# A change to a kernel

A Trainium2 kernel in raw Bass. Each change is traced through the code before it is run; then its result is given, and at the end why.

## The inputs

From the reference program:

~~~python
D_MODEL = 1024
BATCH = 1
SEQ = 512
DEPTH = 1
CHUNK = 64
Q_BLOCK = 128
EPS = 1e-6
GLA_HEADS = 4
GLA_DK = D_MODEL // 2 // GLA_HEADS
GLA_DV = D_MODEL // GLA_HEADS
GLA_GATE_RANK = 16
GLA_GATE_TEMP = 16.0
DSA_HEADS = 8
DSA_HEAD_DIM = 128
IDX_HEADS = 8
IDX_DIM = 64
TOPK_MAX = 256
N_GROUPS = 4
EXPERTS_PER_GROUP = 8
N_EXPERTS = N_GROUPS * EXPERTS_PER_GROUP
TOP_K_EXPERTS = 2
EXPERT_HIDDEN = D_MODEL // 2
GLA_QK_W = GLA_HEADS * GLA_DK
GLA_V_W = GLA_HEADS * GLA_DV
DSA_W = DSA_HEADS * DSA_HEAD_DIM
IN_SPLITS = (GLA_QK_W, GLA_QK_W, GLA_V_W, GLA_GATE_RANK, GLA_V_W,
             DSA_W, DSA_W, DSA_W, IDX_HEADS * IDX_DIM, IDX_DIM, IDX_HEADS,
             D_MODEL, D_MODEL)
IN_WIDTH = sum(IN_SPLITS)
kernel_name = "hybrid_gla_dsa_hiermoe_block"
_drawn_inputs = setup_inputs
def setup_inputs(seed: int = 0) -> dict:
    key = jax.random.key(seed)
    ks = jax.random.split(key, 24)
    f32 = jnp.float32
    L, D, F = DEPTH, D_MODEL, EXPERT_HIDDEN
    def nrm(k, shape, scale):
        return jax.random.normal(k, shape, f32) * scale
    return {
        "x": nrm(ks[0], (BATCH, SEQ, D), 1.0),
        "norm1_g": 1.0 + nrm(ks[1], (L, D), 0.05),
        "w_in": nrm(ks[2], (L, D, IN_WIDTH), D ** -0.5),
        "gla_w_a2": nrm(ks[3], (L, GLA_GATE_RANK, GLA_QK_W), GLA_GATE_RANK ** -0.5),
        "gla_b_a": nrm(ks[4], (L, GLA_QK_W), 0.02),
        "gla_norm_g": 1.0 + nrm(ks[5], (L, GLA_DV), 0.05),
        "dsa_q_norm_g": 1.0 + nrm(ks[6], (L, DSA_HEAD_DIM), 0.05),
        "dsa_k_norm_g": 1.0 + nrm(ks[7], (L, DSA_HEAD_DIM), 0.05),
        "idx_k_ln_g": 1.0 + nrm(ks[8], (L, IDX_DIM), 0.05),
        "idx_k_ln_b": nrm(ks[9], (L, IDX_DIM), 0.02),
        "w_branch_gla": nrm(ks[10], (L, GLA_V_W, D), GLA_V_W ** -0.5),
        "w_branch_dsa": nrm(ks[11], (L, DSA_W, D), DSA_W ** -0.5),
        "w_out": nrm(ks[12], (L, D, D), D ** -0.5),
        "norm2_g": 1.0 + nrm(ks[13], (L, D), 0.05),
        "w_router_group": nrm(ks[14], (L, D, N_GROUPS), D ** -0.5),
        "b_router_group": nrm(ks[15], (L, N_GROUPS), 0.01),
        "w_router_expert": nrm(ks[16], (L, D, N_EXPERTS), D ** -0.5),
        "b_router_expert": nrm(ks[17], (L, N_EXPERTS), 0.01),
        "w_exp_gate": nrm(ks[18], (L, N_EXPERTS, D, F), D ** -0.5),
        "w_exp_up": nrm(ks[19], (L, N_EXPERTS, D, F), D ** -0.5),
        "w_exp_down": nrm(ks[20], (L, N_EXPERTS, F, D), F ** -0.5),
    }
def setup_inputs(seed=0):
    import zlib
    import numpy as np
    out = dict(_drawn_inputs(seed))
    spreads = {}
    factors = {'gla_b_a': 5.175,
     'dsa_q_norm_g': 3.841,
     'dsa_k_norm_g': 3.947,
     'idx_k_ln_b': 3.817,
     'b_router_group': 31.508,
     'b_router_expert': 5.509}
    for name, (base, spread) in spreads.items():
        noise = np.random.default_rng([zlib.crc32(name.encode()), seed]).standard_normal(out[name].shape)
        drawn = base * np.exp(spread * noise) if base else spread * noise
        out[name] = __import__('jax').numpy.asarray(drawn.astype(out[name].dtype))
    for name, factor in factors.items():
        out[name] = (out[name] * factor).astype(out[name].dtype)
    return out
~~~

## The kernel

This version passes the check below. Parts that the changes do not touch are left out, as marked.

~~~python
from contextlib import ExitStack
import numpy as np
import concourse.bass as bass
from concourse import mybir
ALU = mybir.AluOpType
ACT = mybir.ActivationFunctionType
F32 = mybir.dt.float32
F32R = mybir.dt.float32r
BF16 = mybir.dt.bfloat16
I32 = mybir.dt.int32
U32 = mybir.dt.uint32
AX = mybir.AxisListType.X
P = 128
CHUNK = 64
# ... lines 15 to 19 left out
WIDE = 64
NEG = -1.0e30
TAKEN = -3.0e38
PIECE = 4096
class Steps:
# ... lines 25 to 30 left out
    def settle(self, n=None):
        self.eng.wait_ge(self.sem, self.base + (self.n if n is None else n))
def encoder_block(nc, x, norm1_g, w_in, gla_w_a2, gla_b_a, gla_norm_g, dsa_q_norm_g, dsa_k_norm_g,
# ... lines 34 to 36 left out
    _, S, D = x.shape
# ... lines 38 to 43 left out
    ID = idx_k_ln_g.shape[1]
    G = w_router_group.shape[2]
    NE = w_router_expert.shape[2]
    EPG = NE // G
    F = w_exp_gate.shape[3]
    IH = (w_in.shape[2] - (2 * GH * DK + 2 * D + RANK + 3 * D + ID + 2 * D)) // (ID + 1)
    TOPK = min(TOPK_MAX, S // 4)
    T = S // P
    K = D // P
    NCH = S // CHUNK
    BLK = 512
    HALF = F // 2
# ... lines 56 to 63 left out
    PAIRS_E = NE // 2
    MAX_TILES = (S - 1) // SLOTS + 1
    xd = x[0].rearrange("(t p) d -> p t d", p=P)
    outd = out[0].rearrange("(t p) d -> p t d", p=P)
# ... lines 68 to 71 left out
    x2_rows = nc.dram_tensor("x2_rows", (S, D), F32).ap()
# ... lines 73 to 76 left out
    wdd = w_exp_down[0].rearrange("e (h p c) d -> e p h c d", h=2, c=2)
    with ExitStack() as ctx:
# ... lines 79 to 100 left out
        bank = [ctx.enter_context(nc.psum_tensor(f"bank{i}", [P, 512], F32)) for i in range(8)]
        def piece(i, n=1, words=None, off=0):
            return arena[:, i * PIECE + off:i * PIECE + off + (words or n * PIECE - off)]
        def piece_r(i, words=PIECE, off=0):
# ... lines 105 to 128 left out
        x2 = piece(10).rearrange("p (t d) -> p t d", t=T)
# ... lines 130 to 160 left out
        R = len(ring)
# ... lines 162 to 164 left out
        def wdn_half(e, h):
            return second_halves[e] if h == 1 and e < 2 else wdn[e % 3][:, h]
        def both_of(e):
            i, j = ring[2 * e % R], ring[(2 * e + 1) % R]
            a, b = min(i, j), max(i, j)
            both = arena[:, a * PIECE:(b + 1) * PIECE].rearrange("p (q w) -> p q w", w=PIECE)[:, ::(b - a), :]
            return both.rearrange("p q (k f) -> p q k f", k=K), int(i > j)
        def product_bank(e):
            return bank[{1: 6, NE - 1: 4}.get(e, 0)]
        def y_bank(e):
            return bank[{1: 3, NE - 1: 7}.get(e, 1)]
        def gate_half(e):
            return product_bank(e)[:, both_of(e)[1] * HALF:(both_of(e)[1] + 1) * HALF]
        def up_half(e):
            return product_bank(e)[:, (1 - both_of(e)[1]) * HALF:(2 - both_of(e)[1]) * HALF]
# ... lines 180 to 182 left out
        y_hi = [[piece_r(i, 512, at + 512 * hf) for hf in range(2)] for i, at in y_places]
        y_lo = [[piece_r(i, 512, at + 1024 + 512 * hf) for hf in range(2)] for i, at in y_places]
        pick = [piece_r(11, 512, at) for at in (3584, 1024)]
        m_pick = [piece_r(0, 512, 512 * hf) for hf in range(2)]
        m_scratch = piece(0, words=D, off=1024)
        rsg = m2(1024, 2 * TOP_E * T * NE).rearrange("p (k t v e) -> p k t v e", k=TOP_E, t=T, v=2)
        ident = sb("ident", [P, P])
        before = sb("before", [P, P], BF16)
# ... lines 191 to 193 left out
        eps = sb("eps", [P, 1])
        no_token = sb("no_token", [P, MORE, 2], I32)
        bias = [bias0, sb("bias1", [P, 2 * P]), bias2, sb("bias3", [P, 4 * P])]
        in_slot = bias[3][:, :].rearrange("p (t k r) -> p t k r", t=T, k=TOP_E)
# ... lines 198 to 204 stand in the diff
        lngb = sb("lngb", [ID, 2])
        wi = sb("wi", [P, T, IH])
        ms = sb("ms", [P, T])
        rs = sb("rs", [P, T])
# ... lines 209 to 224 left out
        slot_no = sb("slot_no", [P, WIDE])
# ... lines 226 to 246 left out
        idx_pair = sb("idx_pair", [P, PAIRS_E], I32)
        tok_pair = sb("tok_pair", [P, 2, PAIRS_E])
        row_more = sb("row_more", [P, 2], I32)
        tok_more = sb("tok_more", [P, 2])
        names = """setup_done g1_loaded wsm_loaded small_loaded ms_ready xn_ready xT_ready hT_hi_ready hT_lo_ready
# ... lines 252 to 254 left out
            qk_rms_ready qk_ready bias_ready a_ready a_abs a_exp la_ready suf_ready kd_ready kdec_ready
            ind_ready decay_ready kv_ready state_ready o_ready o_normed oT_ready AT_ready logit_ready
            lmax_ready prob_ready probn_ready pT_ready pT_evicted av_done BT_ready AT_used f_free f_ready mix_ready
            x_again low_mix_used x_out_ready x2_ready h2_ms x2_stored x2T_ps x2T_ready lg_ps lg_taken exps_in exps_out
# ... lines 259 to 265 stand in the diff
        wout_lo_ready = [sem(f"wout_lo_ready{i}") for i in range(2)]
        acc_free = [sem(f"acc_free{i}") for i in range(2)]
        x_loaded = [sem(f"x_loaded{i}") for i in range(T)]
        w_loaded = [sem(f"w_loaded{i}") for i in range(8)]
        wgu_loaded = [sem(f"wgu_loaded{i}") for i in range(R)]
        wdn_loaded = [sem(f"wdn_loaded{i}") for i in range(3)]
# ... lines 272 to 274 left out
        N_IQ, N_GQ, N_GK, N_GV, N_GR, N_Q, N_DV, N_SA, N_END = [
# ... lines 276 to 278 left out
        def pair_places(pair):
            b, second = divmod(pair, 2)
            if b in (B_GK, B_GV + 1, B_GR + 1):
                return 2 * 3 + second, 2 * 4 + second
            if b == B_DV:
                return 2 * 10 + 1 - second, 2 * 8 + 1 - second
            if pair == 2 * B_SA:
                return 2 * 5 + 1, 2 * 8
            return 2 * 1 + second, 2 * 2 + second
        def quarter(kind, q):
            at = pair_places(q // 2)[kind == w_hi]
            i, off = at // 2, at % 2 * PAIR
            return (piece(i, words=PAIR, off=off) if kind == w_raw else piece_r(i, PAIR, off)).rearrange(
# ... lines 292 to 305 left out
        split_behind = list(loads_behind)
# ... lines 307 to 309 left out
        ADMITTED = slice(P, S)
        def split_through(n):
            upto = n
            while upto < min(n + 4, Q_END - 1) and split_behind[upto + 1] <= n:
                upto += 1
            return upto
        SETUP_EPS, SETUP_WSM, SETUP_IDENT, SETUP_ALL, SETUP_TOKENS = 1, 2, 3, 4, 5
# ... lines 317 to 326 stand in the diff
        def wdn_loads(e):
            return 16 * (e // 3 + 3)
        def combined_in(e):
# ... lines 330 to 339 stand in the diff
        UNITS = H * T
        SMALL_DMAS = 9
        def first_rows_T(k):
            return bank[2 + k % 6][:, k // 6 * P:(k // 6 + 1) * P]
# ... lines 344 to 352 left out
        def _(sp):
# ... lines 354 to 359 left out
            with nc.allow_non_contiguous_dma(reason="a few narrow columns, once"):
# ... lines 361 to 363 left out
            with nc.allow_non_contiguous_dma(reason="a few narrow columns, once"):
# ... lines 365 to 402 left out
            for hf in range(2):
                sp.dma_start(wout_sb[hf], woutd[:, :, hf * BLK:(hf + 1) * BLK]).then_inc(s["wout_loaded"], 16)
# ... lines 405 to 409 left out
            def load_down(e):
                sp.dma_start(wdn[e % 3], wdd[e]).then_inc(wdn_loaded[e % 3], 16)
            def load_down_half(e, h, c=slice(0, 2)):
                sp.dma_start(wdn_half(e, h)[:, c, :], wdd[e][:, h, c, :]).then_inc(wdn_loaded[e % 3], 16)
# ... lines 414 to 421 left out
            sp.dma_start(x2, xd).then_inc(s["x_again"], 16)
            CHUNKS = slice(0, K), slice(0, K // 2), slice(K // 2, K)
            def load(u, ks=CHUNKS[0]):
# ... lines 425 to 428 left out
                sp.dma_start(w_place[u % R][:, ks, :], src[u // 2][:, ks, :]).then_inc(wgu_loaded[u % R], 16)
            def load_both(e, ks, u):
                sp.dma_start(w_place[2 * e % R][:, ks, :], wgd[e][:, ks, :]).then_inc(wgu_loaded[u % R], 16)
                sp.dma_start(w_place[(2 * e + 1) % R][:, ks, :], wud[e][:, ks, :]).then_inc(wgu_loaded[u % R], 16)
# ... lines 433 to 459 left out
            sp.wait_ge(s["gu_ready"], 1)
# ... lines 461 to 463 left out
            load(R + 2, CHUNKS[1])
            load(R + 3, CHUNKS[1])
            sp.wait_ge(s["gu_ready"], 2)
            load(R + 2, CHUNKS[2])
            load(R + 3, CHUNKS[2])
            for e in range(4, NE - 1):
                if e > 4:
                    sp.wait_ge(s["gu_ready"], e - 2)
# ... lines 472 to 478 left out
                if e == 4:
                    sp.wait_ge(s["y_ready"], 1)
                    load_down_half(3, 0)
                if e < NE - 2:
                    sp.wait_ge(s["y_ready"], e - 2)
                    if e == 4:
                        load_down_half(4, 0)
                    else:
                        load_down(e)
# ... lines 488 to 496 stand in the diff
                sp.wait_ge(s["y_ready"], NE)
                with sp.Fori(0, n_more) as t:
                    e = sp.value_load(own_i[0:1, bass.ds(t, 1)], min_val=0, max_val=NE - 1)
                    sp.wait_ge(s["y_ready"], t + NE)
                    sp.dma_start(w_place[0], expert(wgd, e)).then_inc(s["m_w"], 16)
# ... lines 502 to 510 stand in the diff
        @block.tensor
        def _(pe):
            mm, tr = nc.tensor.matmul, nc.tensor.transpose
# ... lines 514 to 516 left out
            def feature_pass(n, i):
# ... lines 518 to 523 left out
                cols = ADMITTED if n < N_GQ else slice(0, S)
                for k in range(K):
                    last = mm(bank[n % 2][:, cols], w[:, k, :], h[:, k, cols],
# ... lines 527 to 532 left out
            def token_tile(n):
                begin(n)
                b, t = divmod(n, 4)
# ... lines 536 to 602 left out
            def index_logits(u):
                i, h = u // IH + 1, u % IH
                n, half = (i + 1) * P, slice(h % 2 * ID, h % 2 * ID + ID)
# ... lines 606 to 620 left out
            for n in range(N_GV, N_GR):
# ... lines 622 to 628 left out
                elif t < T:
# ... lines 630 to 635 left out
                    mm(bank[3][:, :], suffix[:, :], g_log, start=True, stop=True).then_inc(s["suf_ready"], 1)
# ... lines 637 to 644 left out
            def mean_square(j):
# ... lines 646 to 649 left out
                mm(bank[2][:, :], mean_m[:, :], sq_lo[j % 2], start=False, stop=True).then_inc(s["qk_ms_ready"], 1)
            def pair_kv(t, two):
# ... lines 652 to 658 left out
                for h in (2 * two, 2 * two + 1):
                    for c in range(2):
                        rows = slice(c * CHUNK, (c + 1) * CHUNK)
# ... lines 662 to 665 left out
            def pair_out(t):
# ... lines 667 to 669 left out
                for h in range(GH):
                    for c in range(2):
                        rows = slice(c * CHUNK, (c + 1) * CHUNK)
# ... lines 673 to 810 left out
            PASSES = (HIGH, LOW_MIX, LOW_W), (LOW_MIX, LOW_W, HIGH)
            def out_pass(n, i, ks):
                hf, t = divmod(n, T)
                m, w = ((mix_hi, wout_hi[hf]), (mix_lo, wout_hi[hf]), (mix_hi, wout_lo[hf]))[i]
                first, last_one = i == PASSES[hf][0], i == PASSES[hf][-1]
# ... lines 816 to 853 left out
            def first_rows(t, ks=range(K)):
# ... lines 855 to 858 left out
                if t == 0:
                    pe.wait_ge(s["x2_ready"], 2 * T if K - 1 in ks else T + 1)
# ... lines 861 to 876 left out
            for j in range(T):
                last = mm(bank[3][:, 0:NE], ones_b[:, :], mask_b[:, j, :],
# ... lines 879 to 884 left out
            def slot_scales():
                pe.wait_ge(s["rsg_ready"], 1)
                for t in range(T):
                    for k in range(TOP_E):
                        for half in range(2):
                            last = mm(bank[2][half * WIDE:(half + 1) * WIDE, 0:2 * NE], in_slot[:, t, k, :],
# ... lines 891 to 893 left out
            def gather_transposes(b, done, ks=range(K)):
                for k in ks:
                    last = tr(bank[4 + k // 4 * 3][:, k % 4 * P:(k % 4 + 1) * P],
# ... lines 897 to 918 stand in the diff
                                  halves[k // 2][:, k % 2, hf * 512:(hf + 1) * 512], start=(k == 0), stop=(k == F // P - 1))
                last.then_inc(done, 1)
            def combine_tile(onto, picked, hi, lo, t, done):
                mm(onto, picked[:, t * P:(t + 1) * P], hi, start=True, stop=False)
                mm(onto, picked[:, t * P:(t + 1) * P], lo, start=False, stop=True).then_inc(done, 1)
            def combine(tiles):
                for c in tiles:
                    p, j = divmod(c, TILES)
                    hf, t = divmod(j, T)
                    if t == 0:
                        pe.wait_ge(s["pick_ready"], 2 * p + hf + 1)
                        pe.wait_ge(s["y_lo_ready"], 4 * p + 4 if hf else 4 * p + 3)
# ... lines 931 to 963 stand in the diff
                gather_transposes(p % 2, s["xg_T"], ks)
            def transposes_of(e):
                pe.wait_ge(s["hid_ready"], e + 1)
                hidden_transposes(s["hidT_ps"])
            def down_of(e):
                pe.wait_ge(s["hidT_ready"], e + 1)
# ... lines 970 to 976 stand in the diff
            for e in range(2):
# ... lines 978 to 1000 stand in the diff
                    pe.wait_ge(s["m_w"], t * 48 + 48)
                    pe.wait_ge(s["he_ready"], t + (NE + 1))
                    gate_up(bank[0], both_of(0)[0], 0, s["gu_ready"])
                    pe.wait_ge(s["hid_ready"], t + (NE + 1))
                    hidden_transposes(s["hidT_ps"])
                    pe.wait_ge(s["hidT_ready"], t + (NE + 1))
                    down(bank[1], [wdn[0][:, h] for h in range(2)], 0, s["y_ready"])
                    pe.wait_ge(s["y_lo_ready"], t * 2 + (2 * NE + 2))
                    pe.wait_ge(s["m_pick"], t * 2 + 2)
                    for j in range(TILES):
                        hf, i = divmod(j, T)
                        if j >= 3:
# ... lines 1013 to 1019 stand in the diff
            act.wait_ge(s["setup_done"], SETUP_EPS)
            A(orr[:, 0:1], eps[:, 0:1], ACT.Sqrt)
            def square_rows(i, t):
# ... lines 1023 to 1025 left out
            def root_rows(i, t):
                act.wait_ge(s["ms_ready"], i + 1)
                A(ms[:, t:t + 1], ms[:, t:t + 1], ACT.Sqrt, bias=eps[:, 0:1]).then_inc(s["rs_ready"], 1)
            for i, t in enumerate((*LATER, 0)):
                square_rows(i, t)
                root_rows(i, t)
            done = [1]
            def split_hi(upto):
                while done[0] <= min(upto, Q_END - 1):
                    q = done[0]
# ... lines 1036 to 1038 left out
                    A(quarter(w_hi, q), quarter(w_raw, q), ACT.Copy).then_inc(s["whi_ready"], 1)
                    done[0] += 1
# ... lines 1041 to 1050 left out
            A(wsm_hi, wsm, ACT.Copy).then_inc(s["wsm_hi_ready"], 1)
# ... lines 1052 to 1059 left out
            for c in range(4):
# ... lines 1061 to 1063 left out
                A(qiT[:, c, ADMITTED], bank[n % 2][:, ADMITTED], ACT.Copy).then_inc(acc_free[n % 2], 1)
# ... lines 1065 to 1067 left out
                if c == 3:
                    act.wait_ge(s["ki_norm_step"], KI_VAR)
                    A(ki_raw[0:ID, :], bank[6][0:ID, :], ACT.Sqrt, bias=eps[0:ID, 0:1]).then_inc(s["ki_std_ready"], 1)
            def evict_tokens(n, first, dst, func=ACT.Copy):
                half, t = divmod(n - first, T)
                act.wait_ge(s["acc_ready"], n + 1)
                A(dst[:, t, half * BLK:(half + 1) * BLK], bank[n % 2][:, :], func).then_inc(acc_free[n % 2], 1)
# ... lines 1075 to 1088 left out
            def gate_log(t):
                act.wait_ge(s["a_abs"], t + 1)
                A(g_log, g_abs, ACT.Exp).then_inc(s["act_s"], 1)
                act.wait_ge(s["act_s"], t + 1)
                A(g_abs, g_log, ACT.Ln, bias=one[:, 0:1]).then_inc(s["a_exp"], 1)
# ... lines 1094 to 1110 left out
            def root(j):
# ... lines 1112 to 1114 left out
                A(rms[j % 2], bank[2][:, :], ACT.Sqrt, bias=eps[:, 0:1]).then_inc(s["qk_rms_ready"], 1)
            def evict_out(t, hf):
                act.wait_ge(s["oT_ready"], 2 * t + hf + 1)
                A(AT[:, 4 * hf:4 * hf + 4, t * P:(t + 1) * P],
                  bank[7][:, :].rearrange("p (k t) -> p k t", k=4), ACT.Copy).then_inc(s["AT_ready"], 1)
            for j in range(2 * H):
# ... lines 1121 to 1127 left out
                A(sq_hi[j % 2], sq[j % 2], ACT.Copy).then_inc(s["qk_sq_ready"], 1)
# ... lines 1129 to 1133 left out
                if r == 2:
# ... lines 1135 to 1138 left out
                    last.then_inc(s["act_s"], 1)
                    act.wait_ge(s["act_s"], T + t + 1)
                    A(ors[:, t, :], oms[:, t, :], ACT.Sqrt, bias=eps[:, 0:1]).then_inc(s["ors_ready"], 1)
# ... lines 1142 to 1155 left out
            def hi_of(dst, src, k, done_):
                A(dst[:, k], src[:, k], ACT.Copy).then_inc(s[done_], 1)
# ... lines 1158 to 1163 left out
            def evict_probT(u):
# ... lines 1165 to 1168 left out
                A(probT[u % 2][:, 0:n], bank[4 + u % 2][:, 0:n], ACT.Copy).then_inc(s["pT_evicted"], 1)
            def evict_head(h):
                act.wait_ge(s["av_done"], T * (h + 1))
                A(BT[:, h, :], bank[6 + h % 2][:, :], ACT.Copy).then_inc(s["BT_ready"], 1)
# ... lines 1173 to 1203 left out
            rows = x2_rows.rearrange("(t p) d -> p t d", p=P)
# ... lines 1205 to 1210 left out
            def root_of_x2(t):
                act.wait_ge(s["h2_ms"], T + t + 2)
                A(ms[:, t:t + 1], ms[:, t:t + 1], ACT.Sqrt, bias=ms_first[:, t:t + 1]).then_inc(s["h2_rs"], 1)
            def evict_x2T(t, hf):
                act.wait_ge(s["x2T_ps"], T * hf + t + 1)
                A(x2T[:, 4 * hf:4 * hf + 4, t * P:(t + 1) * P],
                  bank[hf][:, :].rearrange("p (k t) -> p k t", k=4), ACT.Copy).then_inc(s["x2T_ready"], 1)
# ... lines 1218 to 1220 left out
            A(ms_first[:, :], ms_first[:, :], ACT.Identity, bias=eps[:, 0:1]).then_inc(s["h2_ms"], 1)
            act.dma_start(rows[:, :, 0:BLK], x2[:, :, 0:BLK]).then_inc(s["x2_stored"], 16)
            for t in range(T):
                evict_x2T(t, 0)
            for t in range(T):
                act.wait_ge(s["x2_ready"], T + t + 1)
                evict_x2T(t, 1)
                act.dma_start(rows[:, t, BLK:D], x2[:, t, BLK:D]).then_inc(s["x2_stored"], 16)
# ... lines 1229 to 1233 left out
            def high_parts(onto, b, q, done):
                for hf in range(2):
                    half = (hf + q) % 2
                    rows = slice(half * WIDE, (half + 1) * WIDE)
                    A(y_hi[b][hf][rows, :], onto[rows, :], ACT.Copy).then_inc(done, 1)
            act.wait_ge(s["slot_sc_ready"], 1)
# ... lines 1240 to 1258 stand in the diff
                with act.Fori(0, n_more) as t:
                    act.wait_ge(s["m_xg"], t * 16 + 16)
                    A(m_scratch[0:WIDE, :], xg[0][0:WIDE, :], ACT.Square, scale=float(D) ** -0.5,
                      accum_out=m_ms[0:WIDE, :]).then_inc(s["m_sq"], 1)
                    act.wait_ge(s["m_sq"], t + 1)
                    A(m_ms[0:WIDE, :], m_ms[0:WIDE, :], ACT.Sqrt, bias=eps[0:WIDE, 0:1]).then_inc(s["m_root"], 1)
                    act.wait_ge(s["gu_ready"], t + (NE + 1))
                    act.wait_ge(s["m_rs"], t * 3 + 3)
                    A(silu_g, gate_half(0), ACT.Silu, scale=m_sc[:, 0:1]).then_inc(s["silu_ready"], 1)
                    act.wait_ge(s["hidT_ps"], t + (NE + 1))
                    A(hidT, bank[5][:, 0:HALF].rearrange("p (c h s) -> p c h s", c=2, h=2), ACT.Copy)\
# ... lines 1270 to 1283 stand in the diff
            st = Steps(dve, s["dve_s"])
            st.did(V.memset(gate_in[0:GATE_LO, :].bitcast(F32), 1.0))
            st.did(V.memset(gate_in[GATE_LO:GATE_HI_AGAIN, :].bitcast(F32), 0.0))
            st.did(V.memset(gate_in[GATE_HI_AGAIN:GATE_ROWS, :].bitcast(F32), 1.0))
# ... lines 1288 to 1292 left out
            def lo_of_rows(n, k, cols, picture):
                dve.wait_ge(s["hT_hi_ready"], n + k + 1)
                V.scalar_tensor_tensor(hT_lo[:, k, cols], picture, g1c[:, k:k + 1],
                                       hT_hi[:, k, cols].bitcast(F32), ALU.mult, ALU.subtract)\
                    .then_inc(s["hT_lo_ready"], 1)
            for i, t in enumerate(LATER):
# ... lines 1299 to 1304 left out
            V.tensor_tensor(wsm_lo, wsm, wsm_hi.bitcast(F32), ALU.subtract).then_inc(s["wsm_lo_ready"], 1)
            for k in range(K):
                lo_of_rows(K, k, slice(0, P), first_rows_T(k))
# ... lines 1308 to 1335 left out
            for i in range(1, T):
                n = (i + 1) * P
                for h in range(IH):
# ... lines 1339 to 1342 left out
                    else:
                        dve.wait_ge(s["relu_used"], u)
                        V.scalar_tensor_tensor(bias[i][:, :], relu[u % 2][:, 0:n], wi[:, i, h:h + 1],
                                               bias[i][:, :], ALU.mult, ALU.add).then_inc(s["relu_used"], 1)
# ... lines 1347 to 1371 left out
            for t in range(T):
                dve.wait_ge(s["a_exp"], t + 1)
                st.settle()
                V.tensor_tensor(g_log, g_min, g_abs, ALU.subtract).then_inc(s["la_ready"], 1)
# ... lines 1376 to 1411 left out
            for n in range(N_GR, N_Q):
                half, t = divmod(n - N_GR, T)
# ... lines 1414 to 1477 left out
            V.engine_nop().then_inc(s["f_free"], 1)
# ... lines 1479 to 1494 left out
            for k in range(K):
                dve.wait_ge(s["wout_hi_ready"], k + 1)
                V.tensor_tensor(wout_lo[0][:, k, :], wout_sb[0][:, k, :], wout_hi[0][:, k, :].bitcast(F32),
                                ALU.subtract).then_inc(wout_lo_ready[0], 1)
            dve.wait_ge(s["x_again"], 16)
            def add(n):
                hf, t = divmod(n, T)
                dve.wait_ge(s["x_out_ready"], n + 1)
                V.tensor_tensor(x2[:, t, hf * BLK:(hf + 1) * BLK], bank[4 + n % 4][:, :],
                                x2[:, t, hf * BLK:(hf + 1) * BLK], ALU.add).then_inc(s["x2_ready"], 1)
# ... lines 1505 to 1559 left out
            def evict_gathered(q, done, g2=g2w):
# ... lines 1561 to 1565 left out
                last.then_inc(done, 1)
# ... lines 1567 to 1583 left out
            V.engine_nop().then_inc(s["exps_in"], 1)
# ... lines 1585 to 1656 left out
            def add_tile(j, picture):
                hf, t = divmod(j, T)
                return V.tensor_tensor(x2[:, t, hf * BLK:(hf + 1) * BLK], picture,
                                       x2[:, t, hf * BLK:(hf + 1) * BLK], ALU.add)
            def add_combined(tiles):
                for c in tiles:
                    dve.wait_ge(s["comb_ps"], c + 1)
                    if c >= TILES:
                        dve.wait_ge(s["x_added"], c - TILES + 1)
                    add_tile(c % TILES, bank[COMB_BANKS[c % 3]][:, :]).then_inc(s["x_added"], 1)
            def pick_tokens(p):
# ... lines 1668 to 1673 stand in the diff
                V.tensor_tensor(y_lo[b][hf][rows, :], onto[rows, :], y_hi[b][hf][rows, :].bitcast(F32), ALU.subtract)\
                    .then_inc(done, 1)
            def gated(e):
                dve.wait_ge(s["silu_ready"], e + 1)
                if e in (1, NE - 1):
                    dve.wait_ge(s["hidT_ps"], e)
                V.scalar_tensor_tensor(hid, up_half(e), slot_sc[:, 1, e:e + 1], silu_g,
                                       ALU.mult, ALU.mult).then_inc(s["hid_ready"], 1)
            def low_parts(e):
                for hf in range(2):
                    dve.wait_ge(s["y_hi_ready"], 2 * e + hf + 1)
                    low_part(y_bank(e), e // 2 % 2, e % 2, hf, s["y_lo_ready"])
            gated(0)
            gated(1)
            low_parts(0)
            dve.wait_ge(s["xg_T"], 2)
            for q in range(2):
                evict_gathered(q, s["he_ready"])
            low_parts(1)
            pick_tokens(0)
            for e in range(2, NE - 2):
                p, q = divmod(e, 2)
                gated(e)
                if p + 1 < PAIRS_E:
                    dve.wait_ge(s["xg_T"], p + 2)
                    evict_gathered(q, s["he_ready"])
                first, second, third = combined_in(e)
                add_combined(first + second + third)
# ... lines 1702 to 1720 stand in the diff
                    V.tensor_copy(tok_more[0:WIDE, 0:1], row_more[0:WIDE, 0:1])
                    V.tensor_copy(tok_more[WIDE:P, 1:2], row_more[WIDE:P, 0:1]).then_inc(s["m_rs"], 1)
                    dve.wait_ge(s["m_root"], t + 1)
                    V.reciprocal(m_sc[0:WIDE, 0:1], m_ms[0:WIDE, :])
                    V.reciprocal(m_sc[WIDE:P, 0:1], m_ms[0:WIDE, :]).then_inc(s["m_rs"], 1)
# ... lines 1726 to 1728 left out
                    for hf in range(2):
                        V.tensor_scalar(m_pick[hf], tok_iota, tok_more[:, hf:hf + 1], None, ALU.is_equal)\
                            .then_inc(s["m_pick"], 1)
# ... lines 1732 to 1735 left out
                    for hf in range(2):
                        dve.wait_ge(s["y_hi_ready"], t * 2 + (2 * NE + hf + 1))
                        low_part(bank[1], 0, 0, hf, s["y_lo_ready"])
                    for j in range(TILES):
# ... lines 1740 to 1749 stand in the diff
            st = Steps(pool, s["pool_s"])
            def step(instruction):
                st.did(instruction)
                st.settle()
# ... lines 1754 to 1761 left out
            ones_where(ident[:, :], 1.0, (0, 1, [[-1, P]]), (0, -1, [[1, P]]))
            pool.engine_nop().then_inc(s["setup_done"], 1)
# ... lines 1764 to 1779 left out
            def split_lo(first, end):
                for q in range(first, end):
                    pool.wait_ge(s["whi_ready"], q + 1)
                    Q.tensor_tensor(quarter(w_lo, q), quarter(w_raw, q), quarter(w_hi, q).bitcast(F32),
                                    ALU.subtract).then_inc(s["wlo_ready"], 1)
# ... lines 1785 to 1801 left out
            pool.engine_nop().then_inc(s["setup_done"], 1)
# ... lines 1803 to 1858 left out
            for k in range(K):
                pool.wait_ge(s["wout_hi_ready"], K + k + 1)
                Q.tensor_tensor(wout_lo[1][:, k, :], wout_sb[1][:, k, :], wout_hi[1][:, k, :].bitcast(F32),
                                ALU.subtract).then_inc(wout_lo_ready[1], 1)
            pool.wait_ge(s["table_zero"], 16)
            def scatter(entries, k, t, end, done):
                pool.indirect_dma_start(
                    out=row_token, out_offset=bass.IndirectOffsetOnAxis(ap=entries[:, k, t:t + 1], axis=0),
                    in_=entry[:, k, t, :], in_offset=None, bounds_check=end - 1, oob_is_err=False)\
                    .then_inc(done, 16)
# ... lines 1869 to 1880 left out
            def gather(sl, tokens, done):
                pool.indirect_dma_start(
                    out=xg[sl], out_offset=None, in_=x2_rows,
                    in_offset=bass.IndirectOffsetOnAxis(ap=tokens, axis=0),
                    bounds_check=S - 1, oob_is_err=False).then_inc(done, 16)
# ... lines 1886 to 1894 left out
            with pool.If(n_more > 0):
                pool.wait_ge(s["xg_T"], PAIRS_E)
# ... lines 1897 to 1901 left out
                for t in range(MORE):
                    with pool.If(n_more > t):
                        if t >= 1:
                            pool.wait_ge(s["xg_T"], PAIRS_E + t)
                            pool.wait_ge(s["m_sq"], t)
                            pool.wait_ge(s["m_rs"], 3 * t)
                        for half in range(2):
                            pool.dma_start(row_more[half * WIDE:half * WIDE + SLOTS, :],
                                           row_token[t * SLOTS:(t + 1) * SLOTS, :]).then_inc(s["m_idx"], 16)
                        pool.wait_ge(s["m_idx"], 32 * (t + 1))
# ... lines 1912 to 1930 left out
~~~

## The check

Each version is built for the chip and then run in the instruction-level simulator with its race detector on. The run must end, and the outputs must be finite and agree with the reference within bounds. A version can fail by a data race, a semaphore race, a deadlock, NaN or inf, wrong values, a read of memory that it has not written, or a refusal by the build. The simulator fills memory that was never written with NaN and refuses most reads of bytes that still belong to an earlier tile.

## Change 1, to the kernel above

~~~diff
--- before.py
+++ after.py
@@ -198,7 +198,10 @@
         tok_of = m2(2560, T * TOP_E * NE).rearrange("p (t k q e) -> p t k q e", t=T, k=TOP_E, q=2)
         silu_g = bias[1][:, :]
         hid = bias[3][:, 0:256]
-        hidT = bias[3][:, 256:512].rearrange("p (c h s) -> p c h s", c=2, h=2)
+        hidT, hidT_last = [columns.rearrange("p (c h s) -> p c h s", c=2, h=2)
+                           for columns in (bias[3][:, 256:512], piece(5, words=256))]
+        def hidT_of(e):
+            return hidT_last if e == NE - 1 else hidT
         tok_iota = sb("tok_iota", [P, S])[:, :]
         g1c = sb("g1c", [P, K])
         gqk = sb("gqk", [P, 2])
@@ -259,7 +262,7 @@
             maskb_ready rank_ready counts_ready placed idx_ps idx_ready rsg_ready sel_ready last_sel_ready slot_sc_ps slot_sc_ready scattered_more table_zero
             small_w_ready own_ready xg_T he_ready gu_ready silu_ready hid_ready hidT_ps hidT_ready
             gu_part y_ready y_hi_ready y_lo_ready pick_ready comb_ps x_added
-            m_w m_idx m_xg m_pick m_comb m_added
+            m_w m_idx m_xg m_pick m_comb m_added more_added wdn_last
             wr_loaded rs_ready
             ki_std_ready ors_ready h2_rs gla_loaded m_sq m_root m_rs out_stored dve_s act_s pool_s""".split()
         s = {n: sem(n) for n in names}
@@ -317,10 +320,18 @@
         KI_MEAN, KI_CEN, KI_SQ, KI_VAR = 1, 2, 3, 4
         TILES = 2 * T
         COMB_BANKS = (2, 3, 6)
-        COPIED = {3: 0, TILES - 1: 4}
+        COPIED = {1: 0, 3: 2, 5: 3}
+        LAST_BANKS = 6, 0, 1, 2, 4, 3, 5, 7
         ADDED = [j for j in range(TILES) if j not in COPIED]
         def last_added(j):
             return TILES * (PAIRS_E - 1) + ADDED.index(j) + 1
+        def last_copied(j):
+            return 2 * T + list(COPIED).index(j) + 1
+        ALL_ADDED, ALL_COPIED = last_added(ADDED[-1]), 2 * T + len(COPIED)
+        y_last = y_hi[(PAIRS_E - 1) % 2], y_lo[(PAIRS_E - 1) % 2]
+        def rows_of(e, hf):
+            half = (hf + e) % 2
+            return slice(half * WIDE, (half + 1) * WIDE), slice((1 - half) * WIDE, (2 - half) * WIDE)
         LOTS = {R: 4, R + 1: 4, R + 2: 2, R + 3: 2, 2 * NE - 4: 2, 2 * NE - 3: 2, 2 * NE - 2: 2, 2 * NE - 1: 2}
         def wgu_loads(u):
             return 16 * sum(LOTS.get(v, 1) for v in range(u % R, u + 1, R))
@@ -330,10 +341,7 @@
             p, q = divmod(e, 2)
             if p == 0:
                 return [], [], []
-            tiles = list(range(TILES * (p - 1), TILES * p))
-            if p == PAIRS_E - 1:
-                return ([], tiles[6:], []) if q else (tiles[:3], tiles[3:4], tiles[4:6])
-            tiles = tiles[T * q:T * q + T]
+            tiles = list(range(TILES * (p - 1), TILES * p))[T * q:T * q + T]
             first = 2 if q else 0
             return tiles[:first], tiles[first:first + 1], tiles[first + 1:]
         assert NE % 3 == 2 and NE % 2 == 0
@@ -488,9 +496,11 @@
             sp.wait_ge(s["gu_ready"], NE - 3)
             load_both(NE - 1, CHUNKS[1], 2 * NE - 2)
             load_both(NE - 1, CHUNKS[2], 2 * NE - 1)
-            for e in (NE - 2, NE - 1):
-                sp.wait_ge(s["y_ready"], e - 2)
-                load_down(e)
+            sp.wait_ge(s["y_ready"], NE - 4)
+            load_down(NE - 2)
+            sp.wait_ge(s["y_ready"], NE - 3)
+            load_down_half(NE - 1, 0)
+            sp.dma_start(wdn_half(NE - 1, 1), wdd[NE - 1][:, 1]).then_inc(s["wdn_last"], 16)
             sp.wait_ge(s["own_ready"], 1)
             n_more = sp.value_load(own_i[0:1, MORE:MORE + 1], min_val=0, max_val=MORE)
             with sp.If(n_more > 0):
@@ -502,9 +512,13 @@
                     sp.dma_start(w_place[1], expert(wud, e)).then_inc(s["m_w"], 16)
                     sp.dma_start(wdn[0], expert_down(e))\
                         .then_inc(s["m_w"], 16)
-            for j in ADDED:
+                sp.wait_ge(s["more_added"], 1)
+            for j in (1, 0, 3, 2, 5, 4, 6, 7):
                 hf, t = divmod(j, T)
-                sp.wait_ge(s["x_added"], last_added(j))
+                if j in COPIED:
+                    sp.wait_ge(s["act_s"], last_copied(j))
+                else:
+                    sp.wait_ge(s["x_added"], last_added(j))
                 sp.dma_start(outd[:, t, hf * BLK:(hf + 1) * BLK], x2[:, t, hf * BLK:(hf + 1) * BLK])\
                     .then_inc(s["out_stored"], 16)
             sp.wait_ge(s["out_stored"], 16 * TILES)
@@ -897,22 +911,23 @@
                               xg[b].rearrange("p (q k) -> p k q", k=K)[:, k, :], ident[:, :])
                 if K - 1 in ks:
                     last.then_inc(done, 1)
-            def gate_up(onto, both, q, done, parts=(), second_lot=None):
-                for k in range(K):
+            def gate_up(onto, both, q, done, parts=(), ks=range(K)):
+                for k in ks:
                     if k in parts:
                         last.then_inc(s["gu_part"], 1)
-                    if k == K // 2 and second_lot is not None:
-                        pe.wait_ge(*second_lot)
                     for hf in range(2):
                         last = mm(onto[hf * WIDE:(hf + 1) * WIDE, :], hTe[q][:, k, :],
                                   both[:, :, k, hf * HALF:(hf + 1) * HALF], start=(k == 0), stop=(k == K - 1))
-                last.then_inc(done, 1)
+                if K - 1 in ks:
+                    last.then_inc(done, 1)
             def hidden_transposes(done):
                 for c in range(2):
                     last = tr(bank[5][:, c * P:(c + 1) * P], hid.rearrange("p (q c) -> p c q", c=2)[:, c, :], ident[:, :])
                 last.then_inc(done, 1)
-            def down(onto, halves, q, done):
+            def down(onto, halves, q, done, hidT=hidT, second_lot=None):
                 for k in range(F // P):
+                    if k == F // P // 2 and second_lot is not None:
+                        pe.wait_ge(*second_lot)
                     for hf in range(2):
                         half = (hf + q) % 2
                         last = mm(onto[half * WIDE:(half + 1) * WIDE, :], hidT[:, k % 2, k // 2, :],
@@ -931,33 +946,47 @@
                     if c >= 3:
                         pe.wait_ge(s["x_added"], c - 2)
                     combine_tile(bank[COMB_BANKS[c % 3]][:, :], pick[hf], y_hi[p % 2][hf], y_lo[p % 2][hf], t, s["comb_ps"])
+            def keep(j):
+                hf, t = divmod(j, T)
+                mm(bank[LAST_BANKS[j]][:, :], ident[:, :], x2[:, t, hf * BLK:(hf + 1) * BLK], start=True, stop=False)
+            def last_part(j, q):
+                hf, t = divmod(j, T)
+                return mm(bank[LAST_BANKS[j]][:, :], pick[q][:, t * P:(t + 1) * P], y_last[q][hf],
+                          start=(q == 0 and j not in COPIED), stop=(q == 1))
             def combine_last():
-                p = PAIRS_E - 1
-                pe.wait_ge(s["x_added"], TILES * p)
-                for j, b in COPIED.items():
-                    hf, t = divmod(j, T)
-                    mm(bank[b][:, :], ident[:, :], x2[:, t, hf * BLK:(hf + 1) * BLK], start=True, stop=False)
-                for j in range(TILES):
-                    hf, t = divmod(j, T)
-                    if t == 0:
-                        pe.wait_ge(s["pick_ready"], 2 * p + hf + 1)
-                        pe.wait_ge(s["y_lo_ready"], 4 * p + 4 if hf else 4 * p + 3)
-                    b = COPIED[j] if j in COPIED else COMB_BANKS[ADDED.index(j) % 3]
-                    if j not in COPIED and ADDED.index(j) >= 3:
-                        pe.wait_ge(s["x_added"], last_added(ADDED[ADDED.index(j) - 3]))
-                    cols = slice(t * P, (t + 1) * P)
-                    mm(bank[b][:, :], pick[hf][:, cols], y_hi[p % 2][hf], start=j not in COPIED, stop=False)
-                    mm(bank[b][:, :], pick[hf][:, cols], y_lo[p % 2][hf], start=False, stop=True)\
-                        .then_inc(s["comb_ps"], 1)
+                both = 2 * (NE - 2)
+                pe.wait_ge(s["pick_ready"], 2 * PAIRS_E)
+                pe.wait_ge(s["y_lo_ready"], both + 1)
+                for j in range(2):
+                    last_part(j, 0)
+                pe.wait_ge(s["y_lo_ready"], both + 2)
+                for j in range(2, T):
+                    last_part(j, 0)
+                keep(5)
+                last_part(4, 0)
+                pe.wait_ge(s["y_lo_ready"], both + 3)
+                for j in range(T):
+                    last_part(j, 1).then_inc(s["comb_ps"], 1)
+                for j in (5, 6):
+                    last_part(j, 0)
+                pe.wait_ge(s["y_lo_ready"], both + 4)
+                for j in (4, 5, 6):
+                    last_part(j, 1).then_inc(s["comb_ps"], 1)
+                last_part(7, 0)
+                last_part(7, 1).then_inc(s["comb_ps"], 1)
             def product(e):
                 gate, up = 2 * e, 2 * e + 1
-                up_loaded = wgu_loaded[up % R], wgu_loads(up)
                 pe.wait_ge(wgu_loaded[gate % R], wgu_loads(gate))
-                if e < NE - 2:
-                    pe.wait_ge(*up_loaded)
+                pe.wait_ge(wgu_loaded[up % R], wgu_loads(up))
                 pe.wait_ge(s["he_ready"], e + 1)
-                gate_up(product_bank(e), both_of(e)[0], e % 2, s["gu_ready"], {0: (2, 4, 6), 1: (4,)}.get(e, ()),
-                        up_loaded if e >= NE - 2 else None)
+                gate_up(product_bank(e), both_of(e)[0], e % 2, s["gu_ready"], {0: (2, 4, 6), 1: (4,)}.get(e, ()))
+            def product_front(e):
+                pe.wait_ge(wgu_loaded[2 * e % R], wgu_loads(2 * e))
+                pe.wait_ge(s["he_ready"], e + 1)
+                gate_up(product_bank(e), both_of(e)[0], e % 2, s["gu_ready"], ks=range(K // 2))
+            def product_back(e):
+                pe.wait_ge(wgu_loaded[(2 * e + 1) % R], wgu_loads(2 * e + 1))
+                gate_up(product_bank(e), both_of(e)[0], e % 2, s["gu_ready"], ks=range(K // 2, K))
             def next_rows(p, ks=range(K)):
                 pe.wait_ge(s["he_ready"], 2 * p)
                 pe.wait_ge(xg_loaded[p % 2], 16 * ((p + 1) // 2))
@@ -970,7 +999,8 @@
                 pe.wait_ge(wdn_loaded[e % 3], wdn_loads(e))
                 if e >= 1 and y_bank(e) is bank[1]:
                     pe.wait_ge(s["y_lo_ready"], 2 * e)
-                down(y_bank(e), [wdn_half(e, h) for h in range(2)], e % 2, s["y_ready"])
+                down(y_bank(e), [wdn_half(e, h) for h in range(2)], e % 2, s["y_ready"], hidT_of(e),
+                     (s["wdn_last"], 16) if e == NE - 1 else None)
             product(0)
             slot_scales()
             product(1)
@@ -978,23 +1008,37 @@
                 transposes_of(e)
                 next_rows(1, range(e * K // 2, (e + 1) * K // 2))
                 down_of(e)
-            for e in range(2, NE):
+            for e in range(2, NE - 2):
                 first, second, third = combined_in(e)
-                if e < NE - 1:
-                    product(e)
-                if e % 2 == 0 and e < NE - 2:
+                product(e)
+                if e % 2 == 0:
                     next_rows(e // 2 + 1)
                 combine(first)
-                if e == NE - 2:
-                    product(NE - 1)
                 transposes_of(e)
                 combine(second)
                 down_of(e)
                 combine(third)
+            before_last = range(TILES * (PAIRS_E - 2), TILES * (PAIRS_E - 1))
+            product_front(NE - 2)
+            combine(before_last[0:3])
+            product_back(NE - 2)
+            combine(before_last[3:6])
+            transposes_of(NE - 2)
+            product_front(NE - 1)
+            combine(before_last[6:8])
+            product_back(NE - 1)
+            pe.wait_ge(s["x_added"], TILES * (PAIRS_E - 1))
+            keep(1)
+            pe.wait_ge(s["hidT_ready"], NE - 1)
+            transposes_of(NE - 1)
+            keep(3)
+            down_of(NE - 2)
+            down_of(NE - 1)
+            combine_last()
             n_more = pe.value_load(own_i[0:1, MORE:MORE + 1], min_val=0, max_val=MORE)
             with pe.If(n_more > 0):
-                pe.wait_ge(s["x_added"], TILES * (PAIRS_E - 1))
-                pe.wait_ge(s["y_lo_ready"], 2 * NE)
+                pe.wait_ge(s["x_added"], ALL_ADDED)
+                pe.wait_ge(s["act_s"], ALL_COPIED)
                 with pe.Fori(0, n_more) as t:
                     pe.wait_ge(s["m_xg"], t * 16 + 16)
                     gather_transposes(0, s["xg_T"])
@@ -1013,7 +1057,6 @@
                             pe.wait_ge(s["m_added"], t * TILES + (j - 2))
                         combine_tile(bank[COMB_BANKS[j % 3]][:, :], m_pick[hf], y_hi[0][hf], y_lo[0][hf], i, s["m_comb"])
                     pe.wait_ge(s["m_added"], t * TILES + TILES)
-            combine_last()
         @block.scalar
         def _(act):
             A = nc.scalar.activation
@@ -1240,19 +1283,34 @@
             def silu(e):
                 act.wait_ge(s["gu_ready"], e + 1)
                 A(silu_g, gate_half(e), ACT.Silu, scale=slot_sc[:, 0, e:e + 1]).then_inc(s["silu_ready"], 1)
-            for e in range(NE):
+            def evict_hidT(e):
+                act.wait_ge(s["hidT_ps"], e + 1)
+                A(hidT_of(e), bank[5][:, 0:HALF].rearrange("p (c h s) -> p c h s", c=2, h=2), ACT.Copy)\
+                    .then_inc(s["hidT_ready"], 1)
+            for e in range(NE - 2):
                 p, q = divmod(e, 2)
-                if e not in (1, NE - 1):
+                if e != 1:
                     silu(e)
-                act.wait_ge(s["hidT_ps"], e + 1)
-                A(hidT, bank[5][:, 0:HALF].rearrange("p (c h s) -> p c h s", c=2, h=2), ACT.Copy)\
-                    .then_inc(s["hidT_ready"], 1)
-                if e in (0, NE - 2):
+                evict_hidT(e)
+                if e == 0:
                     silu(e + 1)
                 act.wait_ge(s["y_ready"], e + 1)
                 if p >= 2:
                     act.wait_ge(s["comb_ps"], TILES * (p - 1))
                 high_parts(y_bank(e), p % 2, q, s["y_hi_ready"])
+            for e in (NE - 2, NE - 1):
+                silu(e)
+                evict_hidT(e)
+            act.wait_ge(s["comb_ps"], TILES * (PAIRS_E - 2))
+            for e in (NE - 2, NE - 1):
+                act.wait_ge(s["y_ready"], e + 1)
+                for hf in range(2):
+                    rows, _ = rows_of(e, hf)
+                    A(y_last[e % 2][hf][rows, :], y_bank(e)[rows, :], ACT.Copy).then_inc(s["y_hi_ready"], 1)
+            for j in COPIED:
+                hf, t = divmod(j, T)
+                act.wait_ge(s["comb_ps"], TILES * (PAIRS_E - 1) + j + 1)
+                A(x2[:, t, hf * BLK:(hf + 1) * BLK], bank[LAST_BANKS[j]][:, :], ACT.Copy).then_inc(s["act_s"], 1)
             n_more = act.value_load(own_i[0:1, MORE:MORE + 1], min_val=0, max_val=MORE)
             with act.If(n_more > 0):
                 act.wait_ge(s["comb_ps"], TILES * (PAIRS_E - 1))
@@ -1270,14 +1328,6 @@
                         .then_inc(s["hidT_ready"], 1)
                     act.wait_ge(s["y_ready"], t + (NE + 1))
                     high_parts(bank[1], 0, 0, s["y_hi_ready"])
-            for i, (j, b) in enumerate(COPIED.items()):
-                hf, t = divmod(j, T)
-                act.wait_ge(s["comb_ps"], TILES * (PAIRS_E - 1) + j + 1)
-                A(x2[:, t, hf * BLK:(hf + 1) * BLK], bank[b][:, :], ACT.Copy).then_inc(s["act_s"], 1)
-                act.wait_ge(s["act_s"], 2 * T + i + 1)
-                act.dma_start(outd[:, t, hf * BLK:(hf + 1) * BLK], x2[:, t, hf * BLK:(hf + 1) * BLK])\
-                    .then_inc(s["out_stored"], 16)
-            act.wait_ge(s["out_stored"], 16 * TILES)
         @block.vector
         def _(dve):
             V = nc.vector
@@ -1668,6 +1718,13 @@
                 for hf in range(2):
                     V.tensor_scalar(pick[hf], tok_iota, tok_pair[:, hf, p:p + 1], None, ALU.is_equal)\
                         .then_inc(s["pick_ready"], 1)
+            def pick_last():
+                for q in range(2):
+                    for hf in range(2):
+                        rows, _ = rows_of(q, hf)
+                        last = V.tensor_scalar(pick[q][rows, :], tok_iota[rows, :], tok_pair[rows, hf, PAIRS_E - 1:PAIRS_E],
+                                               None, ALU.is_equal)
+                    last.then_inc(s["pick_ready"], 1)
             def low_part(onto, b, q, hf, done):
                 half = (hf + q) % 2
                 rows = slice(half * WIDE, (half + 1) * WIDE)
@@ -1702,19 +1759,25 @@
                 if q == 1:
                     pick_tokens(p)
                 low_parts(e)
-            first, second, third = combined_in(NE - 2)
+            before_last = range(TILES * (PAIRS_E - 2), TILES * (PAIRS_E - 1))
+            add_combined(before_last[0:3])
             gated(NE - 2)
-            add_combined(first)
+            add_combined(before_last[3:8])
+            pick_last()
             gated(NE - 1)
-            add_combined(second + third)
-            low_parts(NE - 2)
-            first, second, third = combined_in(NE - 1)
-            add_combined(first + second + third)
-            pick_tokens(PAIRS_E - 1)
-            low_parts(NE - 1)
+            for e in (NE - 2, NE - 1):
+                for hf in range(2):
+                    rows, other = rows_of(e, hf)
+                    dve.wait_ge(s["y_hi_ready"], 2 * e + hf + 1)
+                    V.tensor_tensor(y_last[e % 2][hf][other, :], y_bank(e)[rows, :],
+                                    y_last[e % 2][hf][rows, :].bitcast(F32), ALU.subtract).then_inc(s["y_lo_ready"], 1)
+            for j in ADDED:
+                dve.wait_ge(s["comb_ps"], TILES * (PAIRS_E - 1) + j + 1)
+                add_tile(j, bank[LAST_BANKS[j]][:, :]).then_inc(s["x_added"], 1)
             n_more = dve.value_load(own_i[0:1, MORE:MORE + 1], min_val=0, max_val=MORE)
             with dve.If(n_more > 0):
-                dve.wait_ge(s["x_added"], TILES * (PAIRS_E - 1))
+                dve.wait_ge(s["x_added"], ALL_ADDED)
+                dve.wait_ge(s["act_s"], ALL_COPIED)
                 with dve.Fori(0, n_more) as t:
                     dve.wait_ge(s["xg_T"], t + (PAIRS_E + 1))
                     evict_gathered(0, s["he_ready"])
@@ -1740,10 +1803,7 @@
                         dve.wait_ge(s["m_comb"], t * TILES + (j + 1))
                         add_tile(j, bank[COMB_BANKS[j % 3]][:, :]).then_inc(s["m_added"], 1)
                     dve.wait_ge(s["m_added"], t * TILES + TILES)
-            for j in ADDED:
-                dve.wait_ge(s["comb_ps"], TILES * (PAIRS_E - 1) + j + 1)
-                dve.wait_ge(s["x_added"], TILES * (PAIRS_E - 1))
-                add_tile(j, bank[COMB_BANKS[ADDED.index(j) % 3]][:, :]).then_inc(s["x_added"], 1)
+                V.engine_nop().then_inc(s["more_added"], 1)
         @block.gpsimd
         def _(pool):
             Q = nc.gpsimd
~~~

### Trace

1. Hunks in order.
- `hidT_last` is 256 words of `piece(5)`, and `hidT_of(e)` picks it for NE-1.
- Semaphores `more_added` and `wdn_last` are new.
- `COPIED` becomes {1:0, 3:2, 5:3}, with new `LAST_BANKS`, `y_last` and `rows_of`. `combined_in` loses its last-pair case.
- SP: the last down weights load as two halves, outputs are stored in the order 1,0,3,2,5,4,6,7, and SP waits on `more_added`.
- PE: `gate_up` takes `ks`, `down` takes `hidT` and `second_lot`. `keep`, `last_part`, a new `combine_last`, `product_front/back` and a new tail order appear; the overflow block comes after the last combine.
- ACT: the loop stops at NE-2, then a tail with copies of tiles 1, 3, 5; its output DMAs are gone.
- DVE: `pick_last`, low parts into the other row half, final adds before the overflow block, and a nop.

2. Constants: NE=32, PAIRS_E=16, T=4, TILES=8. Pair 14 is tiles 112..119. The last pair has b=15%2=1, so `y_last[0]` is `y_hi[1]` and `y_last[1]` is `y_lo[1]`. ADDED=[0,2,4,6,7], so `last_added` gives 121..125, and `last_copied` gives 9, 10, 11.

3. Does the new row packing compute the right sum? For expert q, block hf, the high part lies on half (hf+q)%2 of `y_last[q][hf]` and the low part on the other half. The pick must name expert q's tokens on both halves. In the old layout, half h of `tok_pair[:, hf]` belongs to expert (h-hf)%2. `pick_last` takes rows (hf+q)%2 from column hf, hence expert q, and hf=0,1 cover all 128 rows. One matmul adds high and low. The sum is right.

4. Is the low-part operand form legal? DVE reads PSUM and SBUF from the same `rows` and writes SBUF at `other`, starts 0 and 64. Only one input is PSUM. A shift from 0 to 64 is also in `V.reciprocal(m_sc[WIDE:P, 0:1], m_ms[0:WIDE, :])`. The output is an f32r view, as for `y_lo`.

5. Are `y_last` bytes free? Their last readers are the pair 13 combines, ending at comb_ps 112. ACT does `act.wait_ge(s["comb_ps"], TILES * (PAIRS_E - 2))`=112 before the high parts, and DVE low parts wait y_hi_ready 61..64. Covered. The picks are overwritten after `add_combined(before_last[3:8])`, which waits comb_ps 120. pick_ready goes 30 to 32, matching `2 * PAIRS_E`.

6. Tail for a cycle. PE `product_front(30)` writes bank 0 after `transposes_of(29)` waited hid_ready 30. Combines 112..114 need y_lo_ready 59, given by `low_parts(29)`. `product_back` gives gu_ready 31. Combines 115..117 need x_added 113..115, which DVE's first three adds supply before `gated(30)`. `transposes_of(30)` needs hid_ready 31, with ACT's silu(30) ready. Combines 118 and 119 need x_added 116 and 117, added after `gated(30)`. Then x_added 120 is met before `pick_last` and `gated(31)`, which needs silu_ready 32 from gu_ready 32. No cycle.

7. Split product: front uses k 0..3, and `start=(k == 0)` fires there only; back uses k 4..7 and increments. The combines between write banks 3, 6, 2, not 0 or 4. The first lot is waited on unit 2e and the second on 2e+1; for expert 31, `load_both` counts them on units 62 and 63.

8. hid and hidT: `gated(31)` waits hidT_ps 31 before rewriting `hid`. PE waits hidT_ready 31 before transposes into bank 5 again. With a second hidT, ACT may evict expert 31 while `down_of(30)` reads the first.

9. Who owns `piece(5)` then? The ring, `wdn` and `y_places` definitions are left out. The write follows hidT_ps 32, after every product and combine through 119. Ring weights or the pairs' gathered rows there would be dead; live down weights or `y_last` bytes would not. The printed lines show no such conflict, and the exact owner stays unseen.

10. Down weights: `load_down_half(NE - 1, 0)` adds 16 to `wdn_loaded[1]`, the amount of the replaced full load, so `wdn_loads(31)`=208 keeps its count. Half 1 lands on `wdn_last`=16, waited at k=2, exactly where `halves[k // 2]` becomes 1. The overwritten `wdn[1]` belonged to expert 28, and the wait is y_ready 29. Expert 30 waits 28 for expert 27.

11. Last banks. keep(1) uses bank 0, whose product was read by hid_ready 31. keep(3) uses bank 2, free at x_added 120. Tiles 0 and 1 start at y_lo_ready 61 in banks 6 and 0. Tile 2 uses bank 1 only at 62, when both row halves of expert 30 are read. Tile 4 uses bank 4 after hid_ready 32. keep(5) uses bank 3, free at 120. Tile 6 uses bank 5 after hidT_ready 32. Tile 7 uses bank 7 after y_lo_ready 64. Copied tiles have start=False on q=0 after their identity matmul; each other group clears its own whole bank once.

12. Could ACT and DVE collide in a y bank? ACT's hf=1 read and DVE's hf=0 read lie in different 64-row halves, hence different quadrants, which the Trainium skill's PSUM page says may be accessed together. Final evictions use disjoint banks: ACT 0,2,3 and DVE 6,1,4,5,7.

13. The removed `dve.wait_ge(s["x_added"], TILES * (PAIRS_E - 1))` before the final adds: comb_ps 121 comes from PE after it waited x_added 120, so the x2 read stays ordered. ACT's writes of tiles 1, 3, 5 follow the identity matmuls by the same chain. comb_ps increments run j=0..7, so each wait names its own tile.

14. Overflow path: PE and DVE wait x_added 125 and act_s 11, so all eight banks and x2 are settled. It uses `y_hi[0]`, bank 1 and the default hidT. SP loads after y_ready 32. DVE signals `more_added` after m_added is full, and SP waits for it inside the same condition before storing. act_s was 2T before the copies in the old code too.

15. Output: SP issues all 8 stores, each behind x_added 121..125 or act_s 9..11, and waits out_stored 128. Dropping ACT's final wait leaves nothing uncovered.

16. No fault is established. The riskiest new access is the write of expert 31's hidT into `piece(5)`; its order after all products is given by hidT_ps 32, though its neighbours in the arena are unseen. Low parts in the other row half are closed by y_hi_ready and by comb_ps 112. The forecast is a pass.

Verdict before the run: it passes the check (chance of passing: 80 in 100).

### Result

The version passed the check. It also gave the right result on a Trainium2 chip.

## Why change 1 passed

A near version failed with a semaphore race:

~~~text
SemaphoreRace: PE (I-5542) waits for semaphore $250 wdn_loaded1 >= 208, which can be met by SP (I-440) (incremented it to 208) and also by SP (I-441) (incremented it to 224): on hardware the wait may pass after either.
~~~

From that version to this one:

~~~diff
--- before.py
+++ after.py
@@ -263,5 +263,5 @@
             small_w_ready own_ready xg_T he_ready gu_ready silu_ready hid_ready hidT_ps hidT_ready
             gu_part y_ready y_hi_ready y_lo_ready pick_ready comb_ps x_added
-            m_w m_idx m_xg m_pick m_comb m_added more_added
+            m_w m_idx m_xg m_pick m_comb m_added more_added wdn_last
             wr_loaded rs_ready
             ki_std_ready ors_ready h2_rs gla_loaded m_sq m_root m_rs out_stored dve_s act_s pool_s""".split()
@@ -500,6 +500,6 @@
             load_down(NE - 2)
             sp.wait_ge(s["y_ready"], NE - 3)
-            for h in range(2):
-                load_down_half(NE - 1, h)
+            load_down_half(NE - 1, 0)
+            sp.dma_start(wdn_half(NE - 1, 1), wdd[NE - 1][:, 1]).then_inc(s["wdn_last"], 16)
             sp.wait_ge(s["own_ready"], 1)
             n_more = sp.value_load(own_i[0:1, MORE:MORE + 1], min_val=0, max_val=MORE)
@@ -1001,5 +1001,5 @@
                     pe.wait_ge(s["y_lo_ready"], 2 * e)
                 down(y_bank(e), [wdn_half(e, h) for h in range(2)], e % 2, s["y_ready"], hidT_of(e),
-                     (wdn_loaded[e % 3], wdn_loads(e) + 16) if e == NE - 1 else None)
+                     (s["wdn_last"], 16) if e == NE - 1 else None)
             product(0)
             slot_scales()
~~~

The easiest place to break was the last expert's down weights, loaded as two DMAs so that `down` can start on the first half. Expert 31 uses `wdn_loaded[1]`. `wdn_loads(31)` is 16 * (10 + 3) = 208, and expert 28's load had brought the count to 192.

In the near version both halves incremented that semaphore. PE waited for 208 and later, through `wdn_loads(e) + 16`, for 224. The message names the wait for 208, which either I-440 or I-441 can meet, so reaching 208 did not prove the first half had landed. The checker's rule is in the message. The DMA skill page gives the same hazard on the chip: with two DMAs in flight on one semaphore, the later one's engine completions can fill the count. No chip run of the near version is shown.

Here `load_down_half(NE - 1, 0)` is the only increment from 192 to 208. The second half has `.then_inc(s["wdn_last"], 16)`, and PE waits for `(s["wdn_last"], 16)` at k = 2, where `halves[k // 2]` first reads it. `sp.wait_ge(s["y_ready"], NE - 3)` is 29, so expert 28 has finished with the buffer and its wait for 192 is past.

The trace in hindsight. Step 10 decided it: it recounted 208 on `wdn_loaded[1]`, 16 on `wdn_last`, and the k = 2 wait. It did not say why one semaphore for both halves would fail, and step 16 ranked `piece(5)` as the riskiest access instead. Step 9 rested on left-out lines for the owners of `piece(5)`, and step 3 rested on left-out lines for how `tok_pair` is filled. The simulator pass and the correct chip output settle both doubts for the paths those runs took. Whether they entered the overflow branch is not shown.

To carry over. When one DMA load is split so that its consumer can start on the first part, check that each part's wait counts increments no other DMA in flight can supply. A threshold of +16 on a shared semaphore does not identify the first part while the increments of both parts are unordered.
